# A change to a kernel

A Trainium2 kernel in Tile for eight cores. Each change is traced through the code before it is run; then its result is given, and at the end why.

## The inputs

From the reference program:

~~~python
D_MODEL = 1024
BATCH = 1
SEQ = 1024
DEPTH = 1
GRID_W = 64
CTX_LEN = 256
CHUNK = 64
EPS = 1e-6
NEG_BIG = -1e30
ML_HEADS = 4
ML_QK = D_MODEL // 8
ML_V = D_MODEL // 4
GLA_HEADS = 4
GLA_QK = D_MODEL // 8
GLA_V = D_MODEL // 4
GLA_RANK = 16
GLA_TAU = 16.0
CONV_K = 3
N_GROUPS = 4
EXPERTS_PER_GROUP = 4
N_EXPERTS = N_GROUPS * EXPERTS_PER_GROUP
TOP_K = 2
D_EXPERT = D_MODEL // 2
MOE_BLOCK = 128
ML_QK_W = ML_HEADS * ML_QK
ML_V_W = ML_HEADS * ML_V
GLA_QK_W = GLA_HEADS * GLA_QK
GLA_V_W = GLA_HEADS * GLA_V
IN_SIZES = (ML_QK_W, ML_QK_W, ML_V_W, ML_V_W, 4 * ML_HEADS,
            GLA_QK_W, GLA_QK_W, GLA_V_W, GLA_V_W, 2 * GLA_RANK,
            D_MODEL, D_MODEL)
IN_WIDTH = sum(IN_SIZES)
kernel_name = 'hybrid_mlstm_gla_hmoe_dit'
_drawn_inputs = setup_float32
def setup_float32(seed: int = 0) -> dict:
    key = jax.random.key(0)
    ks = jax.random.split(key, 26)
    def nrm(k, shape, scale):
        return jax.random.normal(k, shape, jnp.float32) * scale
    L = DEPTH
    d = D_MODEL
    inv = d ** -0.5
    gate_offset = jnp.array([0.0, 3.0], jnp.float32)[None, None, :, None]
    return {
        'x': nrm(ks[0], (BATCH, SEQ, d), 1.0),
        'c': nrm(ks[1], (BATCH, d), 1.0),
        'ctx': nrm(ks[2], (BATCH, CTX_LEN, d), 1.0),
        'c_ctx': nrm(ks[3], (d,), 1.0),
        'w_mod': nrm(ks[4], (L, d, 6 * d), 0.5 * inv),
        'b_mod': nrm(ks[5], (L, 6 * d), 0.01),
        'g_norm1': 1.0 + nrm(ks[6], (L, d), 0.1),
        'w_in': nrm(ks[7], (L, d, IN_WIDTH), inv),
        'ml_conv': nrm(ks[8], (L, CONV_K, CONV_K, 2 * ML_QK_W), 1.0 / CONV_K),
        'ml_conv_b': nrm(ks[9], (L, 2 * ML_QK_W), 0.01),
        'b_mgate': (nrm(ks[10], (L, 2, 2, ML_HEADS), 0.1) + gate_offset).reshape(L, 4 * ML_HEADS),
        'ml_norm': 1.0 + nrm(ks[11], (L, ML_V_W), 0.1),
        'gla_w2': nrm(ks[12], (L, 2, GLA_RANK, GLA_QK_W), GLA_RANK ** -0.5),
        'gla_b2': nrm(ks[13], (L, 2, GLA_QK_W), 0.01),
        'gla_norm': 1.0 + nrm(ks[14], (L, GLA_V_W), 0.1),
        'w_proj_m': nrm(ks[15], (L, ML_V_W, d), ML_V_W ** -0.5),
        'w_proj_g': nrm(ks[16], (L, GLA_V_W, d), GLA_V_W ** -0.5),
        'w_out': nrm(ks[17], (L, d, d), inv),
        'g_norm2': 1.0 + nrm(ks[18], (L, d), 0.1),
        'w_grp': nrm(ks[19], (L, d, N_GROUPS), inv),
        'b_grp': nrm(ks[20], (L, N_GROUPS), 0.01),
        'w_rexp': nrm(ks[21], (L, d, N_EXPERTS), inv),
        'b_rexp': nrm(ks[22], (L, N_EXPERTS), 0.01),
        'w_up': nrm(ks[23], (L, N_EXPERTS, d, 2 * D_EXPERT), inv),
        'w_down': nrm(ks[24], (L, N_EXPERTS, D_EXPERT, d), D_EXPERT ** -0.5),
        'g_final': 1.0 + nrm(ks[25], (d,), 0.1),
    }
def setup_float32(seed=0):
    import zlib
    import numpy as np
    out = dict(_drawn_inputs(seed))
    spreads = {}
    factors = {'ctx': 4.483,
     'c_ctx': 6.714,
     'b_mod': 4.567,
     'ml_conv_b': 23.532,
     'ml_norm': 4.913,
     'gla_w2': 2.827,
     'gla_b2': 27.295,
     'gla_norm': 4.153,
     'b_grp': 36.402,
     'b_rexp': 33.886}
    for name, (base, spread) in spreads.items():
        noise = np.random.default_rng([zlib.crc32(name.encode()), seed]).standard_normal(out[name].shape)
        drawn = base * np.exp(spread * noise) if base else spread * noise
        out[name] = __import__('jax').numpy.asarray(drawn.astype(out[name].dtype))
    for name, factor in factors.items():
        out[name] = (out[name] * factor).astype(out[name].dtype)
    return out
def setup_inputs():
    return {k: jnp.asarray(v).astype(jnp.bfloat16) for k, v in setup_float32(0).items()}
~~~

## The kernel

This version passes the check below. Parts that the changes do not touch are left out, as marked.

~~~python
import math
import concourse.bass as bass
from concourse import mybir
from concourse.kernels.custom_comms.mesh import tile_mesh_allgather_device, tile_mesh_alltoall_device, tile_mesh_reducescatter_device
F32 = mybir.dt.float32
BF = mybir.dt.bfloat16
ACT = mybir.ActivationFunctionType
ALU = mybir.AluOpType
AX = mybir.AxisListType
ds = bass.ds
GROUPS = [list(range(8))]
EPS = 1e-6
QSCALE = 128.0 ** -0.5
NEG = -1e30
def input_shard_spec():
    return {}
def kernel(tc, ins, outs):
    nc = tc.nc
    V, S, G, T, Y = nc.vector, nc.scalar, nc.gpsimd, nc.tensor, nc.sync
# ... lines 20 to 24 left out
    def dbg(name, ap):
        hook = globals().get("DBG")
        if hook is not None:
            hook(nc, name, ap)
    def bc(ap, n):
        return ap.unsqueeze(ap.ndim if hasattr(ap, "ndim") else len(ap.shape)).to_broadcast(list(ap.shape) + [n])
    from contextlib import ExitStack
    with ExitStack() as es:
# ... lines 33 to 39 left out
        def pa(shape, dt=F32):
            return psA.tile(shape, dt, name="pa")
        def pb(shape, dt=F32):
            return psB.tile(shape, dt, name="pb")
# ... lines 44 to 57 left out
        S.dma_start(out=xc[:], in_=ins["ctx"][0][ds(pid * 32, 32), :])
# ... lines 59 to 61 left out
        S.dma_start(out=rows[16:24, :], in_=ins["g_norm1"][0, :].rearrange("(k p) -> k p", p=128))
        cb = ins["ml_conv_b"][0, :].rearrange("(j n) -> j n", j=2)
        cw = ins["ml_conv"][0].rearrange("a b n -> (a b) n")
        G.dma_start(out=rows[30:32, :], in_=cb[:, ds(hd * 128, 128)])
        G.dma_start(out=rows[32:41, :], in_=cw[:, ds(hd * 128, 128)])
        G.dma_start(out=rows[41:50, :], in_=cw[:, ds(hd * 128 + 512, 128)])
        G.dma_start(out=rows[50:52, :], in_=ins["gla_b2"][0][:, ds(hd * 128, 128)])
# ... lines 69 to 74 left out
        bg = big.tile([128, 1], BF, name="bg")
        V.memset(bg[:], 0.0)
        for r, off in enumerate([0, 8, 4, 12]):
            Y.dma_start(out=bg[32 * r:32 * r + 1, :], in_=ins["b_mgate"][:, ds(hd + off, 1)])
# ... lines 79 to 98 left out
        def late_loads():
            S.copy(out=wout[0:1, 0, 0:1], in_=vsb[0:1, 4, 0:1])
# ... lines 101 to 105 left out
            Y.dma_start(out=br[:, 0:4], in_=ins["b_grp"][0:1, :].to_broadcast([128, 4]))
            Y.dma_start(out=br[:, 4:20], in_=ins["b_rexp"][0:1, :].to_broadcast([128, 16]))
            Y.dma_start(out=g2b[:], in_=ins["g_norm2"][0:1, :].to_broadcast([128, 1024]))
            Y.dma_start(out=gfb[:], in_=ins["g_final"][:].unsqueeze(0).to_broadcast([128, 1024]))
            Y.dma_start(out=ydram[:, :].rearrange("(p c) (a d) -> p (c a) d", p=128, d=256), in_=zrow[:].unsqueeze(1).to_broadcast([128, 32, 256]))
            for g_ in range(4):
                Y.dma_start(out=wdn[:, g_, :, :], in_=dn_src[g_, ds(jx, 1), ds(hf, 1), :, :, :].squeeze(1).squeeze(0))
        onesf = cst.tile([128, 128], F32, name="onesf")
        G.memset(onesf[:], 1.0)
        idf = cst.tile([128, 128], F32, name="idf")
        G.affine_select(out=idf[:], in_=onesf[:], pattern=[[1, 128]], compare_op=ALU.is_equal, fill=0.0, base=0, channel_multiplier=-1)
        idb = cst.tile([128, 128], BF, name="idb")
        V.tensor_copy(out=idb[:], in_=idf[:])
# ... lines 119 to 123 left out
        G.affine_select(out=utri[:], in_=oneb[:], pattern=[[1, 128]], compare_op=ALU.is_gt, fill=0.0, base=0, channel_multiplier=-1)
# ... lines 125 to 136 left out
        pcols = pb([128, 64], BF)
        T.transpose(pcols[:, 0:52], rows[:, :], idb[0:52, 0:52])
        cols = cst.tile([128, 64], F32, name="cols")
        V.tensor_copy(out=cols[:, 0:52], in_=pcols[:, 0:52])
        cth = cst.tile([128, 16], F32, name="cth")
        S.activation(out=cth[:], in_=cols[:, 0:16], func=ACT.Tanh, scale=0.5)
        V.scalar_tensor_tensor(out=cth[:], in0=cth[:], scalar=1.0, in1=cols[:, 0:16], op0=ALU.add, op1=ALU.mult)
        cs = cst.tile([128, 2, 8], BF, name="cs")
        V.tensor_scalar(out=cs[:].rearrange("p a b -> p (a b)"), in0=cth[:], scalar1=0.5, scalar2=None, op0=ALU.mult)
# ... lines 146 to 150 left out
        V.scalar_tensor_tensor(out=xn[:], in0=xo[:], scalar=1.0, in1=xo[:], op0=ALU.mult, op1=ALU.mult, accum_out=ss[:, 0:1])
        V.scalar_tensor_tensor(out=cn[:], in0=xc[:], scalar=1.0, in1=xc[:], op0=ALU.mult, op1=ALU.mult, accum_out=ss[0:32, 1:2])
# ... lines 153 to 156 left out
        pt = pa([128, 8, 128], BF)
        for k in range(8):
            T.transpose(pt[:, k, :], xn[:, k * 128:(k + 1) * 128], idb[:])
        V.tensor_copy(out=hsend[:, :, 0:128], in_=pt[:])
        pt = pa([128, 8, 32], BF)
        for k in range(8):
            T.transpose(pt[:, k, :], cn[:, k * 128:(k + 1) * 128], idb[0:32, 0:32])
        V.tensor_copy(out=hsend[:, :, 128:160], in_=pt[:])
        hT0 = early.tile([128, 8, 8, 160], BF, name="hT0")
        tile_mesh_allgather_device(tc, hT0[:].rearrange("p r k t -> p r (k t)"), hsend[:].rearrange("p k t -> p (k t)"), "R p f -> S p R f", replica_groups=GROUPS, stream="h")
        def mod_part(p, nv):
            pm = pb([128, 2, 2])
# ... lines 169 to 174 left out
        pm = mod_part(0, 2)
        V.tensor_tensor(out=mine1[:], in0=pm[:], in1=bc(cols[:, 24:26], 2), op=ALU.add)
        tile_mesh_allgather_device(tc, ev1[:], mine1[:].rearrange("p a b -> p (a b)"), "R p f -> S p R f", replica_groups=GROUPS, stream="m")
        sh1 = cst.tile([128, 2, 8], F32, name="sh1")
        A1 = cst.tile([128, 2, 8], F32, name="A1")
        for v in range(2):
            V.tensor_copy(out=sh1[:, v, :].rearrange("p (r b) -> p r b", b=2), in_=ev1[:, 0:4, :].rearrange("p r (b v) -> p r b v", v=2)[:, :, :, v])
            V.scalar_tensor_tensor(out=A1[:, v, :].rearrange("p (r b) -> p r b", b=2), in0=ev1[:, 4:8, :].rearrange("p r (b v) -> p r b v", v=2)[:, :, :, v],
                                   scalar=1.0, in1=cols[:, 16:24].rearrange("p (r b) -> p r b", b=2), op0=ALU.add, op1=ALU.mult)
        hT = hw.tile([128, 8, 1280], BF, name="hT")
# ... lines 185 to 194 stand in the diff
        load_W2()
        SEG = [(0, 256), (256, 512), (768, 512)]
        vsb = big.tile([128, 10, 260], BF, name="vsb")
        G.memset(vsb[:, :, 256:260], 1.0)
        gate = big.tile([128, 8, 256], BF, name="gate")
        pay = big.tile([128, 8, 512], BF, name="pay")
        hss = cst.tile([128, 2, 8], F32, name="hss")
        es1.close()
        def proj_T(lhs, si):
            s0, sn = SEG[si]
            pt = pa([128, 512])
            for k in range(8):
                l = lhs(k)
                T.matmul(pt[0:l.shape[-1], 0:sn], lhsT=l, rhs=hT[:, k, s0:s0 + sn], start=(k == 0), stop=(k == 7))
            return pt
        def proj_vo(c):
            pt = pa([128, 512])
            n = 256 if c < 2 else 512
            for k in range(8):
                T.matmul(pt[:, 0:n], lhsT=hT[:, k, c * 128:(c + 1) * 128], rhs=W[:, k, 256:256 + n], start=(k == 0), stop=(k == 7))
            S.copy(out=vsb[:, c, 0:256], in_=pt[:, 0:256])
            return pt
        def proj_mg(c):
            pt = pa([128, 512])
            for k in range(8):
                T.matmul(pt[:, 0:256], lhsT=hT[:, k, (c + 2) * 128:(c + 3) * 128], rhs=W[:, k, 800:1056], start=(k == 0), stop=(k == 7))
            S.activation(out=pay[:, c, 256:512], in_=pt[:, 0:256], func=ACT.Tanh, scale=0.5)
        wpm = hT[:].rearrange("p k t -> p (k t)")[:, 0:8192].rearrange("p (k n) -> p k n", n=1024)
        wpg = W[:].rearrange("p k t -> p (k t)")[:, 0:8192].rearrange("p (k n) -> p k n", n=1024)
# ... lines 224 to 240 stand in the diff
            with ar as ar, aw as aw:
                nrm = ar.tile([128, 256], BF, name="nrm")
                Y.dma_start(out=nrm[:], in_=ins["ml_norm"][0:1, ds(hd * 256, 256)].to_broadcast([128, 256]))
                for r, off in enumerate([0, 8, 4, 12]):
                    V.tensor_copy(out=wx[:, :, 32 * r:32 * r + 1], in_=W[:, :, ds(hd + 768 + off, 1)])
                nrh = ar.tile([128, 256], BF, name="nrh")
                V.tensor_scalar(out=nrh[:], in0=nrm[:], scalar1=0.5, scalar2=None, op0=ALU.mult)
                qkx = [qkp[:, j, 0:1188].rearrange("p (r c) -> p r c", c=66) for j in range(2)]
                qkc = qkp[:, 1, 1188:1446]
                dgs = ar.tile([128, 18, 128], BF, name="dgs")
                for i in range(18):
                    V.tensor_scalar(out=dgs[:, i, :], in0=idb[:], scalar1=cols[:, 32 + i:33 + i], scalar2=None, op0=ALU.mult)
# ... lines 253 to 267 stand in the diff
                        r0 = 1 + 8 * (si - 1)
                        S.copy(out=qkx[j][:, r0:r0 + 8, 1:65], in_=pt[:].rearrange("p (r c) -> p r c", c=64))
                pt = proj_T(lambda k: W[:, k, 128:256], 0)
                S.copy(out=qkc[:, 1:257], in_=pt[:, 0:256])
                Fc = ar.tile([33, 1280], F32, name="Fc")
                M = ar.tile([33, 1280], F32, name="M")
                G.memset(Fc[:], 0.0)
                G.memset(M[:], 0.0)
                qk = ar.tile([128, 2, 1280], BF, name="qk")
                for j in range(2):
                    for si, (s0, sn) in enumerate(SEG):
                        if si == 0 and j == 0:
                            continue
                        pt = pa([128, 512])
                        if si == 0:
                            for dx in range(3):
                                T.matmul(pt[:, 0:256], lhsT=dgs[:, j * 9 + 3 + dx, :], rhs=qkc[:, dx:dx + 256], start=(dx == 0), stop=(dx == 2))
                        else:
                            r0 = 8 * (si - 1)
                            for dy in range(3):
                                for dx in range(3):
                                    i = dy * 3 + dx
                                    T.matmul(pt[:].rearrange("p (r c) -> p r c", c=64), lhsT=dgs[:, j * 9 + i, :], rhs=qkx[j][:, r0 + dy:r0 + dy + 8, dx:dx + 64], start=(i == 0), stop=(i == 8))
                        S.activation(out=qk[:, j, s0:s0 + sn], in_=pt[:, 0:sn], func=ACT.Silu, bias=cols[:, 30 + j:31 + j])
                for c in range(10):
                    pt = proj_vo(c)
                    if c == 4:
                        late_loads()
                    if c >= 2:
# ... lines 297 to 336 stand in the diff
                ends = ar.tile([128, 2, 10], F32, name="ends")
                prev = ar.tile([128, 2, 10], F32, name="prev")
                dec = ar.tile([128, 2, 10], F32, name="dec")
                D = ar.tile([128, 2, 8, 128], BF, name="D")
                wq = ar.tile([128, 2, 8, 128], BF, name="wq")
                for d in range(2):
                    r = 32 * d
                    e = 127 if d == 0 else 0
# ... lines 345 to 351 stand in the diff
                        V.tensor_copy(out=prev[:, 0, 1:10], in_=ends[:, 0, 0:9])
                        V.tensor_copy(out=prev[:, 0, 0:1], in_=ends[:, 0, 0:1])
                    else:
                        V.tensor_copy(out=prev[:, 1, 0:9], in_=ends[:, 1, 1:10])
                        V.tensor_copy(out=prev[:, 1, 9:10], in_=ends[:, 1, 0:1])
                        V.tensor_copy(out=prev[:, 1, 1:2], in_=ends[:, 1, 1:2])
                    V.tensor_tensor(out=dec[:, d, :], in0=prev[:, d, :], in1=ends[:, d, :], op=ALU.subtract)
                    for hf in range(2):
                        ps3 = pts[1 + hf][:].rearrange("p (c t) -> p c t", t=128)
                        aD = aw.tile([128, 4, 128], F32, name="aD")
                        V.tensor_tensor(out=aD[:], in0=bc(colt["g"][:, d, 2 + 4 * hf:6 + 4 * hf], 128), in1=ps3, op=ALU.subtract)
                        sg_ = 1 if d == 0 else -1
                        G.affine_select(out=aD[:], in_=aD[:], pattern=[[0, 4], [sg_, 128]], compare_op=ALU.is_ge, fill=NEG, base=0, channel_multiplier=-sg_)
                        S.activation(out=D[:, d, 4 * hf:4 * hf + 4, :], in_=aD[:], func=ACT.Exp)
                        aW = aw.tile([128, 4, 128], F32, name="aW")
                        V.tensor_tensor(out=aW[:], in0=bc(prev[:, d, 2 + 4 * hf:6 + 4 * hf], 128), in1=ps3, op=ALU.subtract)
                        S.activation(out=wq[:, d, 4 * hf:4 * hf + 4, :], in_=aW[:], func=ACT.Exp, bias=lnq[:])
                S.activation(out=dec[:], in_=dec[:], func=ACT.Exp)
                dbg("ml_qk", qk[:])
                kw = ar.tile([128, 2, 10, 128], BF, name="kw")
                for (c0, cn) in ((0, 2), (2, 8)):
                    pt = pb([128, 8, 128], BF)
                    for c in range(cn):
                        T.transpose(pt[:, c, :], qk[:, 1, (c0 + c) * 128:(c0 + c + 1) * 128], idb[:])
                    for d in range(2):
                        V.tensor_tensor(out=kw[:, d, c0:c0 + cn, :], in0=pt[:, 0:cn, :], in1=bc(colt["wu"][:, d, c0:c0 + cn], 128), op=ALU.mult)
                qw = ar.tile([128, 2, 8, 128], BF, name="qw")
                for d in range(2):
                    V.tensor_tensor(out=qw[:, d, :, :], in0=qk[:, 0, 256:1280].rearrange("p (c t) -> p c t", t=128), in1=wq[:, d, :, :], op=ALU.mult)
# ... lines 381 to 383 left out
                for i in range(9):
                    for d in range(2):
                        j, nx = orders[d][i], orders[d][i + 1]
                        pt = pc([128, 257])
                        T.matmul(pt[:], lhsT=kw[:, d, j, :], rhs=vsb[:, j, 0:257], start=True, stop=True)
                        if i == 0:
                            V.tensor_copy(out=Cs[:, d, :], in_=pt[:])
                        else:
                            V.scalar_tensor_tensor(out=Cs[:, d, :], in0=Cs[:, d, :], scalar=dec[:, d, j:j + 1], in1=pt[:], op0=ALU.mult, op1=ALU.add)
                        if nx >= 2:
                            S.copy(out=Cb[:, d, nx - 2, :], in_=Cs[:, d, :])
# ... lines 395 to 420 stand in the diff
            with ar as ar, aw as aw:
                nrm = ar.tile([128, 256], BF, name="gnrm")
                Y.dma_start(out=nrm[:], in_=ins["gla_norm"][0:1, ds(hd * 256, 256)].to_broadcast([128, 256]))
                w2p = ar.tile([32, 2, 128], BF, name="w2p")
                G.memset(w2p[:], 0.0)
                for d in range(2):
                    Y.dma_start(out=w2p[16 * d:16 * d + 16, d, :], in_=ins["gla_w2"][0, d][:, ds(hd * 128, 128)])
                lrT = ar.tile([32, 1280], BF, name="lrT")
                for si, (s0, sn) in enumerate(SEG):
                    pt = proj_T(lambda k: W[:, k, 768:800], si)
                    S.copy(out=lrT[:, s0:s0 + sn], in_=pt[0:32, 0:sn])
# ... lines 432 to 461 left out
                for d in range(2):
                    mn = aw.tile([128, 1280], F32, name="mn", tag="f", bufs=4)
                    ab = aw.tile([128, 1280], F32, name="ab", tag="f", bufs=4)
                    mns.append(mn)
                    abs_.append(ab)
                    for (s0, sn) in SEG:
                        pt = pa([128, 512])
                        T.matmul(pt[:, 0:sn], lhsT=w2p[:, d, :], rhs=lrT[:, s0:s0 + sn], start=True, stop=True)
                        S.activation(out=ab[:, s0:s0 + sn], in_=pt[:, 0:sn], func=ACT.Abs, bias=cols[:, 50 + d:51 + d])
                        V.tensor_scalar(out=mn[:, s0:s0 + sn], in0=pt[:, 0:sn], scalar1=cols[:, 50 + d:51 + d], scalar2=0.0, op0=ALU.add, op1=ALU.min)
                    S.activation(out=ab[:], in_=ab[:], func=ACT.Exp, scale=-1.0)
                for d in range(2):
                    S.activation(out=abs_[d][:], in_=abs_[d][:], func=ACT.Ln, bias=1.0)
                for si in (1, 2):
                    pt = proj_T(lambda k: W[:, k, 0:128], si)
                    S.activation(out=qs[:, 4 * si - 4:4 * si, :], in_=pt[:].rearrange("p (c t) -> p c t", t=128), func=ACT.Copy, scale=QSCALE)
                for si, (s0, sn) in enumerate(SEG):
                    pt = proj_T(lambda k: W[:, k, 128:256], si)
                    S.copy(out=ks[:, s0 // 128:(s0 + sn) // 128, :], in_=pt[:, 0:sn].rearrange("p (c t) -> p c t", t=128))
                for c in range(10):
# ... lines 482 to 484 left out
                    if c >= 2:
                        tg = aw.tile([128, 256], BF, name="gtg")
                        S.activation(out=tg[:], in_=pt[:, 256:512], func=ACT.Tanh, scale=0.5)
                        V.scalar_tensor_tensor(out=tg[:], in0=tg[:], scalar=1.0, in1=pt[:, 256:512], op0=ALU.add, op1=ALU.mult)
                        G.tensor_tensor(out=gate[:, c - 2, :], in0=tg[:], in1=nrh[:], op=ALU.mult)
                for d in range(2):
                    mn, ab = mns[d], abs_[d]
                    V.tensor_tensor(out=mn[:], in0=mn[:], in1=ab[:], op=ALU.subtract)
                    for (s0, sn) in SEG:
                        rm = rmask[:, d, 0:sn // 128, :].rearrange("p a b -> p (a b)")
                        if d == 0:
                            V.tensor_tensor_scan(b[:, s0:s0 + sn], rm, mn[:, s0:s0 + sn], 0.0, ALU.mult, ALU.add)
                        else:
                            V.tensor_tensor_scan(b[:, s0:s0 + sn][:, ::-1], rm[:, ::-1], mn[:, s0:s0 + sn][:, ::-1], 0.0, ALU.mult, ALU.add)
                    dbg("gla_b%d" % d, b[:])
# ... lines 500 to 502 left out
                    S.activation(out=dec[:, d, :], in_=b3[:, :, e], func=ACT.Exp, scale=I16)
                    E = aw.tile([128, 8, 128], BF, name="E", tag="h", bufs=3)
                    S.activation(out=E[:], in_=bx, func=ACT.Exp, scale=I16)
                    V.tensor_tensor(out=qt[:, d, :, :], in0=qs, in1=E[:], op=ALU.mult)
                    t1 = aw.tile([128, 10, 128], F32, name="t1", tag="f", bufs=4)
                    V.tensor_tensor(out=t1[:], in0=b3[:, :, e:e + 1].to_broadcast([128, 10, 128]), in1=b3, op=ALU.subtract)
                    Ek = aw.tile([128, 10, 128], BF, name="Ek", tag="h", bufs=3)
                    S.activation(out=Ek[:], in_=t1[:], func=ACT.Exp, scale=I16)
                    V.tensor_tensor(out=Ek[:], in0=Ek[:], in1=ks, op=ALU.mult)
                    for (c0, cn) in ((0, 2), (2, 8)):
                        pt = pb([128, 8, 128], BF)
                        for c in range(cn):
                            T.transpose(pt[:, c, :], Ek[:, c0 + c, :], idb[:])
                        S.copy(out=kn[:, d, c0:c0 + cn, :], in_=pt[:, 0:cn, :])
                    mid = 15 if d == 0 else 16
                    bs = b[:, 256:1280].rearrange("p (u t) -> p u t", t=32)
                    t2 = aw.tile([128, 8, 128], F32, name="t2", tag="f", bufs=4)
                    t2f = t2[:].rearrange("p a b -> p (a b)")
                    V.tensor_tensor(out=t2f.rearrange("p (u t) -> p u t", t=32), in0=bs, in1=bs[:, :, mid:mid + 1].to_broadcast([128, 32, 32]), op=ALU.subtract)
                    V.tensor_scalar(out=t2f, in0=t2f, scalar1=640.0, scalar2=-640.0, op0=ALU.min, op1=ALU.max)
                    E1 = aw.tile([128, 8, 128], BF, name="E1", tag="h", bufs=3)
                    S.activation(out=E1[:], in_=t2[:], func=ACT.Exp, scale=I16)
                    V.tensor_tensor(out=qh[:, d, :, :], in0=qs, in1=E1[:], op=ALU.mult)
                    E2 = aw.tile([128, 8, 128], BF, name="E2", tag="h", bufs=3)
                    S.activation(out=E2[:], in_=t2[:], func=ACT.Exp, scale=-I16)
                    V.tensor_tensor(out=kh[:, d, :, :], in0=ks[:, 2:10, :], in1=E2[:], op=ALU.mult)
                    for n in range(3):
# ... lines 530 to 534 left out
                        tq = aw.tile([128, 8, 32], F32, name="tq", tag="f", bufs=4)
                        V.tensor_tensor(out=tq[:], in0=bx[:, :, 32 * ts:32 * ts + 32], in1=ref.to_broadcast([128, 8, 32]), op=ALU.subtract)
                        Eq = aw.tile([128, 8, 32], BF, name="Eq", tag="h", bufs=3)
                        S.activation(out=Eq[:], in_=tq[:], func=ACT.Exp, scale=I16)
                        V.tensor_tensor(out=qo[:, d, :, 32 * ts:32 * ts + 32], in0=qs[:, :, 32 * ts:32 * ts + 32], in1=Eq[:], op=ALU.mult)
                        w = k1 - k0
                        tk = aw.tile([128, 8, 96], F32, name="tk", tag="f", bufs=4)
                        V.tensor_tensor(out=tk[:, :, 0:w], in0=ref.to_broadcast([128, 8, w]), in1=bx[:, :, k0:k1], op=ALU.subtract)
                        Ekk = aw.tile([128, 8, 96], BF, name="Ekk", tag="h", bufs=3)
                        S.activation(out=Ekk[:, :, 0:w], in_=tk[:, :, 0:w], func=ACT.Exp, scale=I16)
# ... lines 545 to 548 left out
                for i in range(9):
                    for d in range(2):
                        j, nx = orders[d][i], orders[d][i + 1]
                        pt = pc([128, 257])
                        T.matmul(pt[:, 0:256], lhsT=kn[:, d, j, :], rhs=vsb[:, j, 0:256], start=True, stop=True)
                        if i == 0:
                            V.tensor_copy(out=Cs[:, d, :], in_=pt[:, 0:256])
                        else:
                            V.scalar_tensor_tensor(out=Cs[:, d, :], in0=Cs[:, d, :], scalar=dec[:, d, j:j + 1], in1=pt[:, 0:256], op0=ALU.mult, op1=ALU.add)
                        if nx >= 2:
                            S.copy(out=Cb[:, d, nx - 2, :], in_=Cs[:, d, :])
# ... lines 560 to 566 stand in the diff
                    so = pb([128, 128])
                    for ts in range(4):
                        o = so[:, 32 * ts:32 * ts + 32]
                        mms = []
                        if ts >= 1:
                            mms.append((0, ts - 1))
                        if ts <= 2:
                            mms.append((1, ts))
                        for i, (d, n) in enumerate(mms):
                            T.matmul(o, lhsT=kk[:, d, n, c, :], rhs=qo[:, d, c, 32 * ts:32 * ts + 32], start=(i == 0), stop=(i == len(mms) - 1))
                    pm_ = aw.tile([128, 2, 128], F32, name="pm_")
# ... lines 578 to 589 stand in the diff
            gla()
        post = es.enter_context(tc.sbuf_pool(name="post", bufs=1))
        wk = es.enter_context(tc.sbuf_pool(name="wk2", bufs=2))
        dbg("pay", pay[:])
        rcv = post.tile([128, 8, 512], BF, name="rcv")
        tile_mesh_alltoall_device(tc, rcv[:], pay[:], replica_groups=GROUPS)
        wup = post.tile([128, 4, 8, 512], BF, name="wup")
        V.tensor_copy(out=wup[0:1, :, 0, :].rearrange("p g (s c) -> p g s c", s=2)[:, :, :, 0], in_=rcv[0:1, 0, 0:8].rearrange("p (g s) -> p g s", s=2))
        for g_ in range(4):
            for s_ in range(2):
                Y.dma_start(out=wup[:, g_, :, s_ * 256:(s_ + 1) * 256], in_=up_src[g_, ds(jx, 1), :, :, s_, ds(hf, 1), :].squeeze(3).squeeze(0))
# ... lines 601 to 607 left out
        V.tensor_copy(out=ev2b[:], in_=ev2[:])
        gt1h = gate[:].rearrange("p a b -> p (a b)")[:, 0:1024]
        sh2b = vsb[:].rearrange("p a b -> p (a b)")[:, 0:1024]
        A2b = vsb[:].rearrange("p a b -> p (a b)")[:, 1024:2048]
        gt2b = gate[:].rearrange("p a b -> p (a b)")[:, 1024:2048]
        for which, (p, r0, dst) in enumerate([(0, 0, gt1h), (0, 4, sh2b), (1, 0, A2b), (1, 4, gt2b)]):
            for half in range(2):
                pt = pa([128, 512])
                for kk in range(4):
                    k = half * 4 + kk
                    col = ev2b[:, r0 + k // 2, p * 2 + k % 2:p * 2 + k % 2 + 1]
                    T.matmul(pt[:, kk * 128:(kk + 1) * 128], lhsT=col.to_broadcast([128, 128]), rhs=idb[:], start=True, stop=True)
# ... lines 620 to 626 left out
        def transpose_rows(src, dst, nblk):
            for b0 in range(0, nblk, 8):
                pt = pb([128, 8, 128], BF)
# ... lines 630 to 632 left out
                S.copy(out=dst[:, b0 + 4:b0 + 8, :], in_=pt[:, 4:8, :])
        ym = post.tile([128, 1024], BF, name="ym", tag="ym")
        for n in range(2):
            o = slice(n * 512, (n + 1) * 512)
            p1 = pa([128, 512])
            for k in range(8):
                T.matmul(p1[:], lhsT=rcv[:, k // 2, (k % 2) * 128:(k % 2 + 1) * 128], rhs=wpm[:, k, o], start=(k == 0), stop=(k == 7))
            p2 = pa([128, 512])
# ... lines 641 to 651 left out
        for n in range(2):
            o = slice(n * 512, (n + 1) * 512)
            p1 = pa([128, 512])
# ... lines 655 to 660 left out
        dbg("x2", x2[:])
        V.tensor_tensor(out=st2[:, 2:3], in0=st2[:, 0:1], in1=st2[:, 1:2], op=ALU.add)
        V.tensor_scalar(out=st2[:, 2:3], in0=st2[:, 2:3], scalar1=1.0 / 1024, scalar2=EPS, op0=ALU.mult, op1=ALU.add)
        G.tensor_tensor(out=st2[:, 3:4], in0=st2[:, 2:3], in1=mhalf[:, 0:1], op=ALU.pow)
        h2 = post.tile([128, 1024], BF, name="h2", tag="h2")
        for n in range(2):
            o = slice(n * 512, (n + 1) * 512)
# ... lines 668 to 674 left out
        plg = pb([128, 20])
# ... lines 676 to 678 left out
        V.tensor_tensor(out=lg[:], in0=plg[:], in1=br[:], op=ALU.add)
        dbg("lg", lg[:])
# ... lines 681 to 685 left out
        V.tensor_reduce(out=gm, in_=lg[:, 0:4], axis=AX.X, op=ALU.max)
        V.tensor_scalar(out=eg, in0=lg[:, 0:4], scalar1=gm, scalar2=None, op0=ALU.subtract)
        ohg = rt[:, 8:12]
        V.tensor_scalar(out=ohg, in0=eg, scalar1=0.0, scalar2=None, op0=ALU.is_ge)
        S.activation(out=eg, in_=eg, func=ACT.Exp, accum_out=gs)
        V.tensor_tensor(out=ohg, in0=ohg, in1=desc4[:, 0:4], op=ALU.mult)
        V.tensor_reduce(out=rt[:, 2:3], in_=ohg, axis=AX.X, op=ALU.max)
        V.tensor_scalar(out=ohg, in0=ohg, scalar1=rt[:, 2:3], scalar2=None, op0=ALU.is_equal)
        off = rt[:, 12:16]
        V.tensor_scalar(out=off, in0=ohg, scalar1=1e30, scalar2=-1e30, op0=ALU.mult, op1=ALU.add)
        le = rt[:, 16:32]
        V.tensor_tensor(out=le.rearrange("p (g e) -> p g e", e=4), in0=lg[:, 4:20].rearrange("p (g e) -> p g e", e=4), in1=bc(off, 4), op=ALU.add)
# ... lines 698 to 705 left out
        V.scalar_tensor_tensor(out=le2, in0=oh1, scalar=-2e30, in1=le, op0=ALU.mult, op1=ALU.add)
        first_max(le2, m2, oh2, rt[:, 35:36])
        V.tensor_tensor(out=rt[:, 36:37], in0=m2, in1=m1, op=ALU.subtract)
        S.activation(out=rt[:, 37:38], in_=rt[:, 36:37], func=ACT.Exp)
        V.scalar_tensor_tensor(out=rt[:, 38:39], in0=rt[:, 37:38], scalar=1.0, in1=gs, op0=ALU.add, op1=ALU.mult)
        V.reciprocal(out=rt[:, 39:40], in_=rt[:, 38:39])
        V.tensor_tensor(out=rt[:, 40:41], in0=rt[:, 39:40], in1=rt[:, 37:38], op=ALU.mult)
        wts = rt[:, 96:112]
        V.tensor_scalar(out=wts, in0=oh1, scalar1=rt[:, 39:40], scalar2=None, op0=ALU.mult)
        V.scalar_tensor_tensor(out=wts16[:], in0=oh2, scalar=rt[:, 40:41], in1=wts, op0=ALU.mult, op1=ALU.add)
# ... lines 716 to 725 left out
        V.tensor_copy(out=wj[:], in_=wall[:].rearrange("p r (g j) -> p r g j", j=4)[:, :, :, ds(jx, 1)].squeeze(3))
        mk = post.tile([128, 8, 4], F32, name="mk")
        V.tensor_scalar(out=mk[:], in0=wj[:], scalar1=0.0, scalar2=None, op0=ALU.is_gt)
        mkb = post.tile([128, 8, 4], BF, name="mkb")
        V.tensor_copy(out=mkb[:], in_=mk[:])
        mkf = mkb[:].rearrange("p c g -> p (c g)")
        prk = pb([128, 2, 32])
# ... lines 733 to 735 left out
        V.tensor_copy(out=tot[:], in_=prk[:, 1, :].rearrange("p (c g) -> p g c", g=4))
# ... lines 737 to 739 left out
        V.tensor_tensor(out=nbt[:], in0=inc[:, :, 7:8].to_broadcast([128, 4, 8]), in1=thr[:].unsqueeze(1).to_broadcast([128, 4, 8]), op=ALU.is_gt)
        nb = post.tile([128, 3, 4], F32, name="nb")
        V.tensor_reduce(out=nb[:, 0, :], in_=nbt[:], axis=AX.X, op=ALU.add)
        V.tensor_tensor_scan(nb[:, 1, :], onesf[:, 0:4], nb[:, 0, :], 0.0, ALU.mult, ALU.add)
        V.tensor_tensor(out=nb[:, 2, :], in0=nb[:, 1, :], in1=nb[:, 0, :], op=ALU.subtract)
        gbf = post.tile([1, NB, 4], F32, name="gbf")
        V.tensor_tensor(out=gbf[:], in0=nb[0:1, 1, :].unsqueeze(1).to_broadcast([1, NB, 4]), in1=bc(iob[0:1, 0:NB], 4), op=ALU.is_le)
        gbr = post.tile([1, 16], F32, name="gbr")
        V.tensor_reduce(out=gbr[:, 0:NB], in_=gbf[:], axis=AX.X, op=ALU.add)
        V.tensor_scalar(out=gbr[:, 0:NB], in0=gbr[:, 0:NB], scalar1=3.0, scalar2=None, op0=ALU.min)
        V.tensor_copy(out=gbr[:, NB:NB + 1], in_=nb[0:1, 1, 3:4])
        gbi = post.tile([1, 16], I32, name="gbi")
        V.tensor_copy(out=gbi[:, 0:NB + 1], in_=gbr[:, 0:NB + 1])
        ex = post.tile([128, 4, 8], F32, name="ex")
        V.tensor_tensor(out=ex[:], in0=inc[:], in1=tot[:], op=ALU.subtract)
        V.scalar_tensor_tensor(out=ex[:], in0=bc(nb[:, 2, :], 8), scalar=128.0, in1=ex[:], op0=ALU.mult, op1=ALU.add)
        V.tensor_tensor(out=ex[:], in0=ex[:], in1=prk[:, 0, :].rearrange("p (c g) -> p g c", g=4), op=ALU.add)
        V.tensor_tensor(out=ex[:], in0=ex[:], in1=mk[:].rearrange("p c g -> p g c"), op=ALU.mult)
        pos = post.tile([128, 4, 8], F32, name="pos")
        V.tensor_reduce(out=pos[:, 0, :], in_=ex[:].rearrange("p g c -> p c g"), axis=AX.X, op=ALU.add)
        V.tensor_reduce(out=pos[:, 1, :], in_=mk[:], axis=AX.X, op=ALU.add)
        V.tensor_reduce(out=pos[:, 2, :], in_=wj[:], axis=AX.X, op=ALU.add)
        posi = post.tile([128, 3, 8], I32, name="posi")
        V.tensor_copy(out=posi[:, 0, :], in_=pos[:, 0, :])
        V.tensor_single_scalar(out=posi[:, 1, :], in_=posi[:, 0, :], scalar=7, op=ALU.arith_shift_right)
        V.tensor_single_scalar(out=posi[:, 2, :], in_=posi[:, 0, :], scalar=127, op=ALU.bitwise_and)
        bsl = post.tile([128, 2, 8], F32, name="bsl")
        V.tensor_copy(out=bsl[:], in_=posi[:, 1:3, :])
# ... lines 768 to 771 left out
        V.tensor_tensor(out=ohb[:, :, 3, :], in0=iob[:, 0:NB].unsqueeze(1).to_broadcast([128, 8, NB]), in1=bc(bsl[:, 0, :], NB), op=ALU.is_equal)
        V.tensor_tensor(out=ohb[:, :, 3, :], in0=ohb[:, :, 3, :], in1=bc(pos[:, 1, :], NB), op=ALU.mult)
        V.tensor_scalar(out=ohb[:, :, 0, :], in0=ohb[:, :, 3, :], scalar1=iop[:], scalar2=None, op0=ALU.mult)
        V.tensor_tensor(out=ohb[:, :, 1, :], in0=ohb[:, :, 3, :], in1=bc(iob[:, 0:8], NB), op=ALU.mult)
        V.tensor_tensor(out=ohb[:, :, 2, :], in0=ohb[:, :, 3, :], in1=bc(pos[:, 2, :], NB), op=ALU.mult)
        plist = pb([128, 4, NB])
# ... lines 778 to 780 left out
        V.tensor_copy(out=lst[:], in_=plist[:])
# ... lines 782 to 786 left out
        dbg("idx", idx[:])
# ... lines 788 to 793 left out
        def block(b_, xg, gv):
            xgT = wk.tile([128, 8, 128], BF, name="xgT")
            pt = pb([128, 8, 128], BF)
# ... lines 797 to 799 left out
            S.copy(out=xgT[:, 4:8, :], in_=pt[:, 4:8, :])
            pu = pa([128, 512])
# ... lines 802 to 807 left out
            pt2 = pb([128, 2, 128], BF)
# ... lines 809 to 813 left out
            for n in range(2):
# ... lines 815 to 817 left out
                (S.copy if n else V.tensor_copy)(out=yb[:, n * 512:(n + 1) * 512], in_=py[:])
# ... lines 819 to 833 left out
        for n in range(2):
            o = slice(n * 512, (n + 1) * 512)
# ... lines 836 to 849 left out
~~~

## The check

Each version is built for the chip and then run in the instruction-level simulator with its race detector on. The run must end, and the outputs must be finite and agree with the reference within bounds. A version can fail by a data race, a semaphore race, a deadlock, NaN or inf, wrong values, a read of memory that it has not written, or a refusal by the build. The simulator fills memory that was never written with NaN and refuses most reads of bytes that still belong to an earlier tile. Tile gives a tile its slot at its first write; tiles of one tag take their slots in the order in which the code first writes them, while other ready work may be reordered; a deadlock over slots is found when the kernel is built.

## Change 1, to the kernel above

~~~diff
--- before.py
+++ after.py
@@ -185,10 +185,7 @@
         for k in range(8):
             ox, ix = hT[:, k, 256:1280].rearrange("p (r t) -> p r t", t=128), hT0[:, :, k, 0:128]
             oc, ic = hT[:, k, 0:256].rearrange("p (r t) -> p r t", t=32), hT0[:, :, k, 128:160]
-            if k % 4 == 3:
-                S.activation(out=ox, in_=ix, func=ACT.Identity, scale=A1[:, 0, k:k + 1], bias=sh1[:, 0, k:k + 1])
-            else:
-                V.tensor_scalar(out=ox, in0=ix, scalar1=A1[:, 0, k:k + 1], scalar2=sh1[:, 0, k:k + 1], op0=ALU.mult, op1=ALU.add)
+            V.tensor_scalar(out=ox, in0=ix, scalar1=A1[:, 0, k:k + 1], scalar2=sh1[:, 0, k:k + 1], op0=ALU.mult, op1=ALU.add)
             S.activation(out=oc, in_=ic, func=ACT.Identity, scale=A1[:, 1, k:k + 1], bias=sh1[:, 1, k:k + 1])
         dbg("hT", hT[:])
         V.tensor_copy(out=W[0:1, 0, 256:257], in_=hT0[0:1, 0, 0, 0:1])
@@ -224,17 +221,31 @@
         def load_proj():
             Y.dma_start(out=wpm, in_=ins["w_proj_m"][0].rearrange("(k p) n -> p k n", p=128))
             Y.dma_start(out=wpg, in_=ins["w_proj_g"][0].rearrange("(k p) n -> p k n", p=128))
-        def finish(c, h, aw):
+        def fin_norm(c, h, aw):
             jk = aw.tile([128, 256], BF, name="jk2")
             S.activation(out=jk[:], in_=h, func=ACT.Square, accum_out=hss[:, 0, c:c + 1])
             V.tensor_scalar(out=hss[:, 1, c:c + 1], in0=hss[:, 0, c:c + 1], scalar1=1.0 / 256, scalar2=EPS, op0=ALU.mult, op1=ALU.add)
             G.tensor_tensor(out=hss[:, 1, c:c + 1], in0=hss[:, 1, c:c + 1], in1=mhalf[:, 0:1], op=ALU.pow)
+        def fin_gate(c, h, aw):
             y = aw.tile([128, 256], BF, name="yrow")
             V.scalar_tensor_tensor(out=y[:], in0=h, scalar=hss[:, 1, c:c + 1], in1=gate[:, c, :], op0=ALU.mult, op1=ALU.mult)
+            return y
+        def fin_send(c, y):
             pt = pb([128, 2, 128], BF)
             for b in range(2):
                 T.transpose(pt[:, b, :], y[:, b * 128:(b + 1) * 128], idb[:])
-            V.tensor_copy(out=pay[:, c, 0:256].rearrange("p (b t) -> p b t", t=128), in_=pt[:])
+            S.copy(out=pay[:, c, 0:256].rearrange("p (b t) -> p b t", t=128), in_=pt[:])
+        def out_loop(stage_h, aw):
+            hs, ys = {}, {}
+            for t in range(8 + 2):
+                if t < 8:
+                    hs[t] = stage_h(t)
+                if 1 <= t < 9:
+                    ys[t - 1] = fin_gate(t - 1, hs[t - 1], aw)
+                if t < 8:
+                    fin_norm(t, hs[t], aw)
+                if t >= 2:
+                    fin_send(t - 2, ys[t - 2])
         def mlstm():
             ar = tc.sbuf_pool(name="arm", bufs=1)
             aw = tc.sbuf_pool(name="armw", bufs=3)
@@ -253,15 +264,45 @@
                 gi = ar.tile([33, 1280], F32, name="gi")
                 lf = ar.tile([33, 1280], F32, name="lf")
                 af = ar.tile([33, 1280], F32, name="af")
+                Fc = ar.tile([33, 1280], F32, name="Fc")
+                M = ar.tile([33, 1280], F32, name="M")
+                nbg = ar.tile([128, 1], F32, name="nbg")
+                V.tensor_scalar(out=nbg[:], in0=bg[:], scalar1=-1.0, scalar2=None, op0=ALU.mult)
+                for t_ in (gi, lf, af):
+                    G.memset(t_[:], 0.0)
+                def scan_pos(s0, sn):
+                    return (256 - s0 - sn) if s0 < 256 else (256 + 1280 - s0 - sn)
+                def bview(row, s0, sn):
+                    p0 = scan_pos(s0, sn)
+                    return row[32:33, p0:p0 + sn][:, ::-1]
                 for si, (s0, sn) in enumerate(SEG):
                     pt = proj_T(lambda k: wx[:, k, :], si)
-                    S.activation(out=gi[:, s0:s0 + sn], in_=pt[0:33, 0:sn], func=ACT.Identity, bias=bg[0:33, :])
-                    S.activation(out=lf[:, s0:s0 + sn], in_=pt[64:97, 0:sn], func=ACT.Identity, bias=bg[64:97, :])
-                S.activation(out=af[:], in_=lf[:], func=ACT.Abs)
+                    V.tensor_scalar(out=gi[0:1, s0:s0 + sn], in0=pt[0:1, 0:sn], scalar1=bg[0:1, :], scalar2=None, op0=ALU.add)
+                    V.tensor_scalar(out=bview(gi, s0, sn), in0=pt[32:33, 0:sn], scalar1=bg[32:33, :], scalar2=None, op0=ALU.add)
+                    S.activation(out=af[0:1, s0:s0 + sn], in_=pt[64:65, 0:sn], func=ACT.Abs, bias=bg[64:65, :])
+                    S.activation(out=bview(af, s0, sn), in_=pt[96:97, 0:sn], func=ACT.Abs, bias=bg[96:97, :])
+                    S.activation(out=lf[0:1, s0:s0 + sn], in_=pt[64:65, 0:sn], func=ACT.Relu, scale=-1.0, bias=nbg[64:65, :])
+                    S.activation(out=bview(lf, s0, sn), in_=pt[96:97, 0:sn], func=ACT.Relu, scale=-1.0, bias=nbg[96:97, :])
                 S.activation(out=af[:], in_=af[:], func=ACT.Exp, scale=-1.0)
                 S.activation(out=af[:], in_=af[:], func=ACT.Ln, bias=1.0)
-                V.scalar_tensor_tensor(out=lf[:], in0=lf[:], scalar=0.0, in1=af[:], op0=ALU.min, op1=ALU.subtract)
-                one = onesf[0:33, 0:1].to_broadcast([33, 1280])
+                V.tensor_tensor_scan(Fc[:], lf[:], af[:], 0.0, ALU.add, ALU.add)
+                g = gi
+                V.tensor_tensor(out=g[:], in0=gi[:], in1=Fc[:], op=ALU.add)
+                V.tensor_tensor_scan(M[:], g[:], g[:], NEG, ALU.max, ALU.max)
+                wu = lf
+                V.tensor_tensor(out=wu[:].rearrange("p (c t) -> p c t", t=128), in0=g[:].rearrange("p (c t) -> p c t", t=128),
+                                in1=M[:].rearrange("p (c t) -> p c t", t=128)[:, :, 127:128].to_broadcast([33, 10, 128]), op=ALU.subtract)
+                enm = af
+                V.tensor_tensor(out=enm[:], in0=Fc[:], in1=M[:], op=ALU.subtract)
+                V.tensor_scalar(out=enm[:], in0=enm[:], scalar1=88.0, scalar2=None, op0=ALU.min)
+                for s0, sn in ((0, 256), (256, 1024)):
+                    G.tensor_copy(out=Fc[32:33, s0:s0 + sn], in_=bview(g, s0, sn))
+                S.activation(out=enm[0:1, :], in_=enm[0:1, :], func=ACT.Exp)
+                for s0, sn in ((0, 256), (256, 1024)):
+                    S.activation(out=gi[32:33, s0:s0 + sn], in_=bview(enm, s0, sn), func=ACT.Exp)
+                S.activation(out=wu[0:1, :], in_=wu[0:1, :], func=ACT.Exp)
+                for s0, sn in ((0, 256), (256, 1024)):
+                    S.activation(out=af[32:33, s0:s0 + sn], in_=bview(wu, s0, sn), func=ACT.Exp)
                 for j in range(2):
                     for si in (1, 2):
                         pt = proj_T(lambda k: W[:, k, j * 128:(j + 1) * 128], si)
@@ -297,40 +338,15 @@
                         tg = aw.tile([128, 256], BF, name="tg")
                         S.activation(out=tg[:], in_=pt[:, 256:512], func=ACT.Tanh, scale=0.5)
                         V.scalar_tensor_tensor(out=gate[:, c - 2, :], in0=tg[:], scalar=1.0, in1=nrh[:], op0=ALU.add, op1=ALU.mult)
-                def rv(t, a, b):
-                    return t[32:33, a:b][:, ::-1]
-                def ov(n):
-                    return onesf[32:33, 0:1].to_broadcast([1, n])
-                V.tensor_tensor_scan(Fc[0:1, :], one[0:1, :], lf[0:1, :], 0.0, ALU.mult, ALU.add)
-                V.tensor_tensor_scan(rv(Fc, 0, 256), ov(256), rv(lf, 0, 256), 0.0, ALU.mult, ALU.add)
-                V.tensor_tensor_scan(rv(Fc, 256, 1280), ov(1024), rv(lf, 256, 1280), Fc[32:33, 0:1], ALU.mult, ALU.add)
-                g = gi
-                V.tensor_tensor(out=g[:], in0=gi[:], in1=Fc[:], op=ALU.subtract)
-                V.tensor_tensor_scan(M[0:1, :], g[0:1, :], g[0:1, :], NEG, ALU.max, ALU.max)
-                V.tensor_tensor_scan(rv(M, 0, 256), rv(g, 0, 256), rv(g, 0, 256), NEG, ALU.max, ALU.max)
-                V.tensor_tensor_scan(rv(M, 256, 1280), rv(g, 256, 1280), rv(g, 256, 1280), M[32:33, 0:1], ALU.max, ALU.max)
-                enm = af
-                V.tensor_tensor(out=enm[:], in0=Fc[:], in1=M[:], op=ALU.add)
-                S.activation(out=enm[:], in_=enm[:], func=ACT.Exp, scale=-1.0)
-                wu = lf
-                G.memset(wu[:], 0.0)
-                for d in range(2):
-                    r = 32 * d
-                    Mv = M[r:r + 1, :].rearrange("p (c t) -> p c t", t=128)
-                    e = 127 if d == 0 else 0
-                    V.tensor_tensor(out=wu[r:r + 1, :].rearrange("p (c t) -> p c t", t=128), in0=g[r:r + 1, :].rearrange("p (c t) -> p c t", t=128),
-                                    in1=Mv[:, :, e:e + 1].to_broadcast([1, 10, 128]), op=ALU.subtract)
-                S.activation(out=wu[:], in_=wu[:], func=ACT.Exp)
-                dbg("ml_M", M[:])
-                dbg("ml_g", g[:])
                 colt = {}
-                for nm, row in (("g", g), ("enm", enm), ("wu", wu)):
-                    pt = pa([128, 10, 33])
+                for nm, row, rowb in (("g", g, Fc), ("wu", wu, af), ("enm", enm, gi)):
+                    pts = [pa([128, 10]), pa([128, 10])]
                     for c in range(10):
-                        T.transpose(pt[:, c, :], row[:, c * 128:(c + 1) * 128], idf[0:33, 0:33])
+                        T.matmul(pts[0][:, c:c + 1], lhsT=row[0:1, c * 128:(c + 1) * 128], rhs=onesf[0:1, 0:1], start=True, stop=True)
+                        T.matmul(pts[1][:, c:c + 1], lhsT=rowb[32:33, c * 128:(c + 1) * 128], rhs=onesf[32:33, 0:1], start=True, stop=True)
                     ct = ar.tile([128, 2, 10], F32, name="col" + nm)
                     for d in range(2):
-                        V.tensor_copy(out=ct[:, d, :], in_=pt[:, :, 32 * d])
+                        V.tensor_copy(out=ct[:, d, :], in_=pts[d][:])
                     colt[nm] = ct
                 lnq = ar.tile([128, 1], F32, name="lnq")
                 G.memset(lnq[:], math.log(QSCALE))
@@ -345,7 +361,7 @@
                     pts = []
                     for si, (s0, sn) in enumerate(SEG):
                         pt = pa([128, 512])
-                        T.matmul(pt[:, 0:sn], lhsT=onesf[r:r + 1, :], rhs=M[r:r + 1, s0:s0 + sn], start=True, stop=True)
+                        T.matmul(pt[:, 0:sn], lhsT=onesf[r:r + 1, :], rhs=(M[0:1, s0:s0 + sn] if d == 0 else bview(M, s0, sn)), start=True, stop=True)
                         pts.append(pt)
                         V.tensor_copy(out=ends[:, d, s0 // 128:(s0 + sn) // 128], in_=pt[:, 0:sn].rearrange("p (c t) -> p c t", t=128)[:, :, e])
                     if d == 0:
@@ -395,26 +411,34 @@
                 for c in range(8):
                     proj_mg(c)
                 load_proj()
-                for c in range(8):
-                    sp = pb([128, 128])
-                    cs_ = slice((2 + c) * 128, (3 + c) * 128)
-                    T.matmul(sp[:], lhsT=qk[:, 1, cs_], rhs=qk[:, 0, cs_], start=True, stop=True)
+                P = ar.tile([128, 2, 8, 128], BF, name="P")
+                for h_ in range(2):
+                    sp = pb([128, 4, 128])
+                    for i in range(4):
+                        c = 4 * h_ + i
+                        cs_ = slice((2 + c) * 128, (3 + c) * 128)
+                        T.matmul(sp[:, i, :], lhsT=qk[:, 1, cs_], rhs=qk[:, 0, cs_], start=True, stop=True)
+                    for d in range(2):
+                        V.scalar_tensor_tensor(out=P[:, d, 4 * h_:4 * h_ + 4, :], in0=sp[:], scalar=QSCALE, in1=D[:, d, 4 * h_:4 * h_ + 4, :], op0=ALU.mult, op1=ALU.mult)
+                def stage_h(c):
                     hs = aw.tile([128, 256], F32, name="hs")
+                    rds, nms = [], []
                     for d in range(2):
-                        P = aw.tile([128, 128], BF, name="P")
-                        V.scalar_tensor_tensor(out=P[:], in0=sp[:], scalar=QSCALE, in1=D[:, d, c, :], op0=ALU.mult, op1=ALU.mult)
                         nm = pa([128, 257])
-                        T.matmul(nm[:], lhsT=P[:], rhs=vsb[:, 2 + c, 0:257], start=True, stop=False)
+                        T.matmul(nm[:], lhsT=P[:, d, c, :], rhs=vsb[:, 2 + c, 0:257], start=True, stop=False)
                         T.matmul(nm[:], lhsT=qw[:, d, c, :], rhs=Cb[:, d, c, :], start=False, stop=True)
-                        rd = aw.tile([128, 1], F32, name="rd")
+                        nms.append(nm)
+                        rds.append(aw.tile([128, 1], F32, name="rd%d" % d))
+                    for nm, rd, d in zip(nms, rds, range(2)):
                         V.tensor_scalar(out=rd[:], in0=nm[:, 256:257], scalar1=-1.0, scalar2=colt["enm"][:, d, 2 + c:3 + c], op0=ALU.mult, op1=ALU.max)
+                    for nm, rd in zip(nms, rds):
                         V.tensor_tensor(out=rd[:], in0=rd[:], in1=nm[:, 256:257], op=ALU.max)
+                    for nm, rd in zip(nms, rds):
                         V.reciprocal(out=rd[:], in_=rd[:])
-                        if d == 0:
-                            S.activation(out=hs[:], in_=nm[:, 0:256], func=ACT.Copy, scale=rd[:])
-                        else:
-                            V.scalar_tensor_tensor(out=hs[:], in0=nm[:, 0:256], scalar=rd[:], in1=hs[:], op0=ALU.mult, op1=ALU.add)
-                    finish(c, hs[:], aw)
+                    S.activation(out=hs[:], in_=nms[0][:, 0:256], func=ACT.Copy, scale=rds[0][:])
+                    V.scalar_tensor_tensor(out=hs[:], in0=nms[1][:, 0:256], scalar=rds[1][:], in1=hs[:], op0=ALU.mult, op1=ALU.add)
+                    return hs[:]
+                out_loop(stage_h, aw)
         def gla():
             ar = tc.sbuf_pool(name="garm", bufs=1)
             aw = tc.sbuf_pool(name="garmw", bufs=3)
@@ -560,7 +584,7 @@
                 for c in range(8):
                     proj_mg(c)
                 load_proj()
-                for c in range(8):
+                def scores(c):
                     sd = pa([128, 2, 128])
                     for d in range(2):
                         T.matmul(sd[:, d, :], lhsT=kh[:, d, c, :], rhs=qh[:, d, c, :], start=True, stop=True)
@@ -578,12 +602,18 @@
                     V.tensor_tensor(out=pm_[:], in0=sd[:], in1=msk[:], op=ALU.mult)
                     V.tensor_tensor(out=pm_[:, 0, :], in0=pm_[:, 0, :], in1=so[:], op=ALU.add)
                     P = aw.tile([128, 128], BF, name="gP")
-                    V.tensor_tensor(out=P[:], in0=pm_[:, 0, :], in1=pm_[:, 1, :], op=ALU.add)
+                    G.tensor_tensor(out=P[:], in0=pm_[:, 0, :], in1=pm_[:, 1, :], op=ALU.add)
+                    return P
+                Ps = {0: scores(0)}
+                def stage_h(c):
+                    if c < 7:
+                        Ps[c + 1] = scores(c + 1)
                     nm = pa([128, 256])
-                    T.matmul(nm[:], lhsT=P[:], rhs=vsb[:, 2 + c, 0:256], start=True, stop=False)
+                    T.matmul(nm[:], lhsT=Ps[c][:], rhs=vsb[:, 2 + c, 0:256], start=True, stop=False)
                     T.matmul(nm[:], lhsT=qt[:, 0, c, :], rhs=Cb[:, 0, c, :], start=False, stop=False)
                     T.matmul(nm[:], lhsT=qt[:, 1, c, :], rhs=Cb[:, 1, c, :], start=False, stop=True)
-                    finish(c, nm[:], aw)
+                    return nm[:]
+                out_loop(stage_h, aw)
         with tc.If(pid < 4) as cmp:
             mlstm()
         with cmp.Else():
~~~

### Trace

1. The diff in order.
 - Hunk 1: the modulation of `hT` for k%4==3 moves from S to V. Buffers `hT`, `hT0`, `A1`, `sh1`.
 - Hunk 2: `finish` is split into `fin_norm`, `fin_gate`, `fin_send`; the copy to `pay` moves to S; `out_loop` skews the stages over ten trips. Tags `jk2`, `yrow`, and pools behind `pa`, `pb`.
 - Hunk 3: `Fc`, `M`, `nbg` are allocated early. Gate rows `gi`, `lf`, `af` are written per row, row 32 in scan order. Scans, `g`, `wu`, `enm` are computed before the q/k projections.
 - Hunk 4: the old scans go, and `colt` is built by K=1 matmuls from `(g, Fc)`, `(wu, af)`, `(enm, gi)`.
 - Hunk 5: the broadcast of `M` uses `bview(M, ...)` for d=1.
 - Hunk 6: `P` for all chunks is made ahead; `stage_h` for mLSTM.
 - Hunks 7 and 8: `scores` and `stage_h` for GLA, with one sum moved to G.

2. Hunk 1. `V.tensor_scalar(out=ox, in0=ix, scalar1=A1[:, 0, k:k + 1], scalar2=sh1[...], op0=ALU.mult, op1=ALU.add)` gives in·A1+sh1, the same as the Identity activation. All eight k are written. This closes.

3. Hunk 2, order of stages. t=0: `stage_h(0)`, `fin_norm(0)`. t=1: `stage_h(1)`, `fin_gate(0)`, `fin_norm(1)`. t=2: `stage_h(2)`, `fin_gate(1)`, `fin_norm(2)`, `fin_send(0)`. t=8: `fin_gate(7)`, `fin_send(6)`. t=9: `fin_send(7)`. Does `fin_gate(c)` read `hss[:, 1, c]` before it is written? `fin_norm(c)` comes one trip earlier, so it does not. `hs` lives for two trips and `yrow` for two, with bufs=3. The S copy out of PSUM to SBUF is legal for ScalarE.

4. Hunk 3, views. `scan_pos(0,256)`=0, `scan_pos(256,512)`=256+1280−768=768, `scan_pos(768,512)`=256. Row 32 is therefore filled as 0..256, 768..1280, 256..768, each reversed, and all 1280 entries are written. The context is scanned first and the main sequence after it, both backwards, as the old reversed scans did. Rows 1 to 31 come from the `G.memset` of the three tiles, so full-row operations read written bytes.

5. Hunk 3, arithmetic. `lf`=relu(−(x+b)), `af`=log(1+exp(−|x+b|)); the scan with add, add gives Fc = Σ −log sigmoid, the old Fc negated. `g = gi + Fc` then equals the old g, and `enm` = Fc − M equals the old −(F+M), capped at 88. Both agree. Pointer scalars sit on the same partition as their inputs (0, 32, 64, 96). `bg` is bf16, and the Trainium skill's VectorE page lets a [P, 1] scalar be read at its own dtype.

6. Hunk 3, reuse of rows. Row 32 of `g` is copied to `Fc[32:33]` in natural order; then `gi[32:33]` receives exp(enm) and `af[32:33]` receives exp(wu). Is anything overwritten before its read? `enm` row 32 is read into `gi` before `af[32:33]` is written, and `g` row 32 is copied before `gi[32:33]` is written. Tile tracks these orders. At the end of the hunk the backward g lies in `Fc[32:33]` and the running maxima lie in `M`.

7. What stands between hunks 3 and 4? Hunk 3 covers old lines 253 to 267, and hunk 4 starts at old 297. New starts are 264 and 338; 264+45=309 follows old 268, an offset of 41, and 338−297=41. So old lines 268 to 296 are unchanged. They are printed, and 272 to 275 read:
 `Fc = ar.tile([33, 1280], F32, name="Fc")`
 `M = ar.tile([33, 1280], F32, name="M")`
 `G.memset(Fc[:], 0.0)`
 `G.memset(M[:], 0.0)`
 Formerly these came before the scans. Now the scans are above them. Both Python names are rebound to fresh tiles, which are zeroed after the results were computed.

8. Does the second allocation deadlock, as the pool has bufs=1? The old `Fc` and `M` have their last accesses in hunk 3 (the `G.tensor_copy`, the `wu` and `enm` subtractions). No later line can name them, since the names are rebound. None of those accesses depends on the new memsets. The slots come free and the memsets run; every later read is of written zeros, so there is neither deadlock nor stale read.

9. Who reads the new tiles? Hunk 4: `for nm, row, rowb in (("g", g, Fc), ...)` transposes `Fc[32:33]`, so `colt["g"][:, 1, :]` is 0. Hunk 5 broadcasts `M[0:1]` and `bview(M, ...)`: all `pts` are 0. Then `ends`=0, `prev`=0, `dec`=exp(0)=1. For d=0, `aD` = `colt["g"][:, 0]` − 0, so the forward `D` = exp(g) without the stabilising maximum. For d=1, `D` = 1 inside the triangle. `wq` is QSCALE everywhere. Yet `kw` uses `wu` scaled by the true M, and `enm` uses the true M. The mLSTM result is wrong in both directions.

10. Finite or not? g = gi + Fc, with Fc a growing sum of softplus(−f). The forget offset is 3.0. On main tokens the modulated input has spread a little above 1, about 0.08 per token, near 80 over 1024. On context tokens `c_ctx` is scaled by 6.714 and `w_mod` by 0.5·inv, so shift and scale have spread above 2, and the gate logit a spread near 3. The mean softplus is then some tenths or more, about 100 over 256 tokens, varying by head. A forward g well above 88.7 in the main chunks is to be expected for at least one of four heads. exp there exceeds fp32 and bf16 range, so `D` is inf.

11. Propagation. `P` = sp·QSCALE·inf = ±inf where the mask is open, and masked entries are exp(NEG)=0. `nm` sums ±inf times mixed-sign `vsb`, which gives NaN; with one open entry it gives ±inf, the denominator is inf, its reciprocal 0, and inf·0 is NaN. That passes through `hs`, `fin_gate` and `pay` to the all-to-all. If no head overflowed, finite wrong values would remain.

12. Remaining places. The hunk 4 matmuls on row tiles 0 and 32 write separate `pa` tiles, so two row tiles do not write one bank at the same time, which the PSUM page of the Trainium skill forbids. Each column is a single start/stop matmul, so cleared bits lose nothing. Hunk 6: `sp` is 4·128·4=2048 bytes, one bank, with no open accumulation. `nms` holds two `pa` tiles, and both reads follow both matmul pairs.

13. Hunks 7 and 8: `G.tensor_tensor` reads `pm_` and writes `P`, both SBUF, legal for GpSimd. `Ps[c+1]` is made before `Ps[c]` is consumed, within bufs=3. `nm` of trip t−1 is released by `fin_gate(t-1)`, which reads `hss` and `gate` and needs no later `pa` tile, so no cycle follows. The buffer counts behind `pa` and `pb` are left out.

14. Weighing. The certain fault is the retained reallocation and zeroing of `Fc` and `M` after their values were computed. It builds and is ordered, so it shows in numbers. The unstabilised `exp(g)` should overflow first and put inf, then NaN, into the mLSTM heads; finite wrong values are the alternative if the gate sums stay below about 88.

Verdict before the run: it produces NaN or inf (chance of passing: 3 in 100).

### Result

The version produced NaN or inf.

~~~text
concourse.bass_interp.WorkerFailure: Worker process crashed during simulation: 1 (exit code 1), 2 (exit code 1), 3 (exit code 1), 4 (exit code 1)
Worker 1 raised bass_rust.NonfiniteError: dt.float32@aD_739_set:[[512, 128], [1, 512]]_acted has 33024 nonfinite elements, 50.390625%
(The other workers' errors are in this exception's `raised`, and on stderr.)
~~~

## Trying a fix

Steps 7 and 9 found this fault. Worker 1's 33024 nonfinite elements, 50.390625% of `aD_739_set`, equal 4·128·129/2, four inclusive triangles: every unmasked entry of one `aD` half, with zeroed `M` subtracted. A repair must keep the scanned `Fc` and `M`.

~~~diff
--- before.py
+++ after.py
@@ -311,8 +311,4 @@
                 pt = proj_T(lambda k: W[:, k, 128:256], 0)
                 S.copy(out=qkc[:, 1:257], in_=pt[:, 0:256])
-                Fc = ar.tile([33, 1280], F32, name="Fc")
-                M = ar.tile([33, 1280], F32, name="M")
-                G.memset(Fc[:], 0.0)
-                G.memset(M[:], 0.0)
                 qk = ar.tile([128, 2, 1280], BF, name="qk")
                 for j in range(2):
~~~

With the second allocation and both memsets gone, `colt["g"]` and the broadcast receive the scanned values, so open `aD` entries are at most about zero. Both scans write all 33 rows, so nothing needs clearing. `Fc` and `M` now hold their slots longer, within the same tags and space. The reversed `bview(M, ...)` operand, the K=1 matmuls and the skewed output loops may hide a second fault, but by the code they agree. Chance of passing: 87 in 100.

The patched version passed the check.

The run confirms that the four retained lines were the fault: with them gone, the check passes, though the patched version was not run on a chip. The patch cures the fault and keeps the whole of the change. The hunks passed together; no run tested the reversed `bview` operands, the K=1 matmuls or the skewed loops alone. The printed code shows no other place to mend.

## Why change 1 failed

The rule that decides the case lies in the code: a second `tile()` bound to the same Python name is a new tile, and every later use of the name means that one. Tile orders the accesses to each tile, but does not connect the new tile with the values of the old one. Before the change the allocations and memsets stood above the scans, so the scans filled the very tiles from which `g`, `enm` and `wu` were computed and which the broadcast of `M` read. In the changed version `colt["g"]` also reads row 32 of `Fc` itself.

On a chip the same instructions would feed zeros for the maxima, so this is real harm, though it was not run there.

The trace in hindsight. Step 7 decided it, by using the hunk offsets to show that the old allocations and memsets remain between the new scans and their readers; step 9 followed the zeros. The message settles step 10's open question of overflow. Step 10's gate spreads were estimates, and the message confirms only the overflow. The run stopped at the `Exp` itself, so step 11's path to NaN was not reached. The patched version passed with nothing but those lines removed, which bears out steps 7 and 9.

To carry over. When a block that computes into a tile is moved earlier, check whether the tile's old allocation and memset still stand below it: they rebind the name, and every later reader gets the fresh zeros.
